# A change to a kernel

A Trainium2 kernel in Tile for eight cores. Each change is traced through the code before it is run; then its result is given, and at the end why.

## The reference

~~~python
import jax, jax.numpy as jnp
from jax import lax
import numpy as np
D_MODEL = 2048
BATCH = 1
SEQ = 512
DEPTH = 1
D_A = D_MODEL // 2
HEAD_SIZE = 64
N_HEADS_A = D_A // HEAD_SIZE
LORA_W = 64
LORA_A = 64
D_B = D_MODEL // 2
CONV_GROUPS = 16
CONV_WIDTH = 3
N_BRANCH = 2
RMS_EPS = 1e-6
GN_EPS = 64e-5
COLS_A = 3 * D_A + LORA_W + LORA_A
OFF_ZA = COLS_A
OFF_B = OFF_ZA + D_A
OFF_GATE = OFF_B + 4 * D_B
N_IN = OFF_GATE + N_BRANCH * D_MODEL
kernel_name = "hybrid_rwkv7_shortconv_gated_merge"
def rms_norm(x, g):
    xf = x.astype(jnp.float32)
    y = xf * lax.rsqrt(jnp.mean(xf * xf, axis=-1, keepdims=True) + RMS_EPS)
    return (y * g.astype(jnp.float32)).astype(x.dtype)
def shift_time(u, n):
    return jnp.pad(u, ((0, 0), (n, 0), (0, 0)))[:, : u.shape[1]]
def wkv7_scan(r, decay, k, v, kk, b):
    def step(S, inp):
        r_t, w_t, k_t, v_t, kk_t, b_t = inp
        sa = jnp.einsum('bhvk,bhk->bhv', S, -kk_t)
        S = (S * w_t[:, :, None, :]
             + sa[..., None] * b_t[:, :, None, :]
             + v_t[..., None] * k_t[:, :, None, :])
        y_t = jnp.einsum('bhvk,bhk->bhv', S, r_t)
        return S, y_t
    xs = (jnp.swapaxes(r, 0, 1), jnp.swapaxes(decay, 0, 1), jnp.swapaxes(k, 0, 1),
          jnp.swapaxes(v, 0, 1), jnp.swapaxes(kk, 0, 1), jnp.swapaxes(b, 0, 1))
    bsz, _, nh, n = r.shape
    S0 = jnp.zeros((bsz, nh, n, n), jnp.float32)
    _, y = lax.scan(step, S0, xs)
    return jnp.swapaxes(y, 0, 1)
def rwkv7_mix(pa, w0, w2, a0, a2, k_k, k_a, r_k, lnx_g, lnx_b):
    bsz, t, _ = pa.shape
    pa = pa.astype(jnp.float32)
    r = pa[..., :D_A]
    k = pa[..., D_A:2 * D_A]
    v = pa[..., 2 * D_A:3 * D_A]
    xw = pa[..., 3 * D_A:3 * D_A + LORA_W]
    xa = pa[..., 3 * D_A + LORA_W:]
    f = lambda p: p.astype(jnp.float32)
    w_log = -jax.nn.softplus(-(f(w0) + jnp.tanh(xw) @ f(w2))) - 0.5
    decay = jnp.exp(-jnp.exp(w_log))
    a = jax.nn.sigmoid(f(a0) + xa @ f(a2))
    hs = (bsz, t, N_HEADS_A, HEAD_SIZE)
    kk = (k * f(k_k)).reshape(hs)
    kk = kk / jnp.maximum(jnp.sqrt(jnp.sum(kk * kk, axis=-1, keepdims=True)), 1e-12)
    k = k * (1.0 + (a - 1.0) * f(k_a))
    r_h, k_h, v_h = r.reshape(hs), k.reshape(hs), v.reshape(hs)
    b_h = kk * a.reshape(hs)
    y = wkv7_scan(r_h, decay.reshape(hs), k_h, v_h, kk, b_h)
    mu = jnp.mean(y, axis=-1, keepdims=True)
    var = jnp.mean(jnp.square(y - mu), axis=-1, keepdims=True)
    y = ((y - mu) * lax.rsqrt(var + GN_EPS)).reshape(bsz, t, D_A) * f(lnx_g) + f(lnx_b)
    bonus = jnp.sum(r_h * k_h * f(r_k), axis=-1, keepdims=True) * v_h
    return y + bonus.reshape(bsz, t, D_A)
def short_conv_mix(pb, conv_w):
    bg = pb[..., :D_B]
    cg = pb[..., D_B:2 * D_B]
    hb = pb[..., 2 * D_B:]
    u = cg * hb
    y = conv_w[0] * shift_time(u, 2) + conv_w[1] * shift_time(u, 1) + conv_w[2] * u
    return bg * y
def setup_float32(seed: int = 0) -> dict:
    key = jax.random.key(0)
    ks = jax.random.split(key, 24)
    L, D = DEPTH, D_MODEL
    nrm = lambda k, s, sc: jax.random.normal(k, s, jnp.float32) * sc
    return {
        "x": nrm(ks[0], (BATCH, SEQ, D), 1.0),
        "c": nrm(ks[1], (BATCH, D), 1.0),
        "ada_w": nrm(ks[2], (L, D, 3 * D), 0.5 * D ** -0.5),
        "ada_b": nrm(ks[3], (L, 3 * D), 0.01),
        "pre_gain": 1.0 + nrm(ks[4], (L, D), 0.05),
        "post_gain": 1.0 + nrm(ks[5], (L, D), 0.05),
        "w_in": nrm(ks[6], (L, D, N_IN), D ** -0.5),
        "mu_shift": jax.random.uniform(ks[7], (L, COLS_A), jnp.float32),
        "w0": nrm(ks[8], (L, D_A), 1.0),
        "w2": nrm(ks[9], (L, LORA_W, D_A), 0.5 * LORA_W ** -0.5),
        "a0": nrm(ks[10], (L, D_A), 0.5),
        "a2": nrm(ks[11], (L, LORA_A, D_A), 0.5 * LORA_A ** -0.5),
        "k_k": 0.85 + nrm(ks[12], (L, D_A), 0.05),
        "k_a": 1.0 + nrm(ks[13], (L, D_A), 0.05),
        "r_k": nrm(ks[14], (L, N_HEADS_A, HEAD_SIZE), 0.1),
        "lnx_gain": 1.0 + nrm(ks[15], (L, D_A), 0.05),
        "lnx_bias": nrm(ks[16], (L, D_A), 0.01),
        "conv_w": nrm(ks[17], (L, CONV_WIDTH, D_B), CONV_WIDTH ** -0.5),
        "p_a": nrm(ks[18], (L, D_A, D), D_A ** -0.5),
        "p_b": nrm(ks[19], (L, D_B, D), D_B ** -0.5),
        "w_out": nrm(ks[20], (L, D, D), D ** -0.5),
    }
def reference_float32(x, c, ada_w, ada_b, pre_gain, post_gain, w_in, mu_shift, w0, w2, a0, a2,
              k_k, k_a, r_k, lnx_gain, lnx_bias, conv_w, p_a, p_b, w_out):
    D = D_MODEL
    c_act = jax.nn.silu(c)
    for l in range(DEPTH):
        mod = c_act @ ada_w[l] + ada_b[l]
        shift = mod[:, None, :D]
        scale = mod[:, None, D:2 * D]
        gate = mod[:, None, 2 * D:]
        h = rms_norm(x, pre_gain[l]) * (1.0 + scale) + shift
        proj = h @ w_in[l]
        pa = proj[..., :COLS_A]
        pa = pa + (shift_time(pa, 1) - pa) * mu_shift[l]
        z_a = proj[..., OFF_ZA:OFF_B]
        pb = proj[..., OFF_B:OFF_B + 3 * D_B]
        z_b = proj[..., OFF_B + 3 * D_B:OFF_GATE]
        g_a = proj[..., OFF_GATE:OFF_GATE + D]
        g_b = proj[..., OFF_GATE + D:]
        y_a = rwkv7_mix(pa, w0[l], w2[l], a0[l], a2[l], k_k[l], k_a[l], r_k[l],
                        lnx_gain[l], lnx_bias[l]).astype(x.dtype)
        y_a = (y_a * jax.nn.silu(z_a)) @ p_a[l]
        y_b = (short_conv_mix(pb, conv_w[l]) * jax.nn.silu(z_b)) @ p_b[l]
        m = jax.nn.sigmoid(g_a) * y_a + jax.nn.sigmoid(g_b) * y_b
        o = m @ w_out[l]
        x = x + gate * rms_norm(o, post_gain[l])
    return x
_drawn_inputs = setup_float32
def setup_float32(seed=0):
    import zlib
    import numpy as np
    out = dict(_drawn_inputs(seed))
    spreads = {}
    factors = {'ada_b': 4.421,
     'post_gain': 3.69,
     'w2': 3.985,
     'k_k': 36.959,
     'k_a': 4.656,
     'lnx_gain': 6.495,
     'lnx_bias': 51.062}
    for name, (base, spread) in spreads.items():
        noise = np.random.default_rng([zlib.crc32(name.encode()), seed]).standard_normal(out[name].shape)
        drawn = base * np.exp(spread * noise) if base else spread * noise
        out[name] = __import__('jax').numpy.asarray(drawn.astype(out[name].dtype))
    for name, factor in factors.items():
        out[name] = (out[name] * factor).astype(out[name].dtype)
    return out
def setup_inputs():
    return {k: jnp.asarray(v).astype(jnp.bfloat16) for k, v in setup_float32(0).items()}
def reference(**inputs):
    out = reference_float32(**{k: v.astype(jnp.float32) for k, v in inputs.items()})
    return jax.tree.map(lambda v: v.astype(jnp.bfloat16), out)
~~~

## The kernel

This version passes the check below.

~~~python
import concourse.bass as bass
from concourse import mybir
BF = mybir.dt.bfloat16
F32 = mybir.dt.float32
ALU = mybir.AluOpType
ACT = mybir.ActivationFunctionType
AX = mybir.AxisListType
KAP = 0.6065306597126334
ALL = ("core_a", "core_b", "hbm")
G = [list(range(8))]
def input_shard_spec():
    s1 = (None, ALL)
    return {
        "x": (None, None, ALL),
        "pre_gain": s1, "post_gain": s1,
        "w0": s1, "a0": s1, "k_k": s1, "k_a": s1,
        "lnx_gain": s1, "lnx_bias": s1,
        "r_k": (None, ALL, None),
        "w2": (None, None, ALL), "a2": (None, None, ALL),
        "conv_w": (None, None, ALL),
        "p_a": (None, None, ALL), "p_b": (None, None, ALL), "w_out": (None, None, ALL),
    }
def kernel(tc, ins, outs):
    nc = tc.nc
    out = outs[0]
    V, S, P, T = nc.vector, nc.scalar, nc.gpsimd, nc.tensor
    pid = nc.sync.partition_id()
    with tc.sbuf_pool(name="sb", bufs=1) as sb, \
         tc.sbuf_pool(name="rf", bufs=11) as rf, \
         tc.sbuf_pool(name="rb", bufs=7) as rb, \
         tc.sbuf_pool(name="cj", bufs=4) as cj, \
         tc.psum_pool(name="pj", bufs=3) as pj, \
         tc.psum_pool(name="sc", bufs=4) as sc, \
         tc.psum_pool(name="sm", bufs=1) as sm, \
         tc.sbuf_pool(name="mr", bufs=2) as mr:
        def t_(shape, dt, name):
            return sb.tile(shape, dt, name=name)
        def f_(name):
            return rf.tile([128, 512], F32, name=name, tag="rf")
        def b_(name):
            return rb.tile([128, 512], BF, name=name, tag="rb")
        TAGS = {"P1": "ta", "P8": "ta", "N4t": "ta", "X3": "ta", "T1": "tb", "T4": "tb", "X1": "tb",
                "T2": "tc", "TD": "tc", "X2": "tc", "P2": "td", "NN": "td", "P4": "te", "N2": "te"}
        def c_(shape, dt, name):
            return cj.tile(shape, dt, name=name, tag=TAGS.get(name[:-1], name[:-1]))
        def pjt():
            return pj.tile([128, 512], F32, name="pjt")
        def sct(shape):
            return sc.tile(shape, F32, name="sct")
        def smt(shape):
            return sm.tile(shape, F32, name="smt")
        def after(a, b):
            tc.add_manual_dep(a.ins, b.ins.name, mybir.DependencyInfo(mybir.DependencyClass.NoSync, mybir.DependencyReason.SCHED_ONLY), reason="queue order")
            return a
        SY = nc.sync
        wv = ins["w_in"].rearrange("l (ko p) n -> p (l ko) n", p=128)
        av = ins["ada_w"].rearrange("l (ko p) n -> p (l ko) n", p=128)
        mu, ab = ins["mu_shift"], ins["ada_b"]
        crow = t_([16, 128], BF, "crow")
        arow = t_([10, 128], BF, "arow")
        prow = t_([14, 128], BF, "prow")
        xs = t_([128, 4, 256], BF, "xs")
        ada = sb.tile([128, 2, 16, 256], BF, name="ada", tag="big1")
        l2 = t_([128, 128], BF, "l2")
        S.dma_start(out=xs[:], in_=ins["x"].rearrange("b (j p) d -> p (b j) d", p=128))
        SY.dma_start(out=crow[:], in_=ins["c"].rearrange("b (k p) -> (b k) p", p=128))
        def adal(q, k0, k1):
            return SY.dma_start(out=ada[:, q, k0:k1], in_=av[:, k0:k1, bass.ds(pid * 256 + q * 2048, 256)])
        adal(1, 0, 8)
        adal(0, 0, 8)
        for q in range(3):
            SY.dma_start(out=arow[4 + 2 * q:6 + 2 * q, :], in_=ab[:, bass.ds(pid * 256 + q * 2048, 256)].rearrange("l (i p) -> (l i) p", p=128))
        SY.dma_start(out=arow[0:2, :], in_=ins["pre_gain"].rearrange("l (i p) -> (l i) p", p=128))
        SY.dma_start(out=arow[2:4, :], in_=ins["post_gain"].rearrange("l (i p) -> (l i) p", p=128))
        SY.dma_start(out=prow[7:10, :], in_=mu[:, 0:3072].rearrange("l (s c) -> (l s) c", s=3)[:, bass.ds(pid * 128, 128)])
        warm = t_([128, 1], F32, "warm")
        V.memset(warm[:], 0.0)
        S.activation(warm[:], warm[:], ACT.Tanh)
        W = {}
        gate = [None]
        wlk = sb.tile([128, 4, 16, 128], BF, name="wlk", tag="big3")
        def gated(d):
            if gate[0] is not None:
                tc.add_manual_dep(d.ins, gate[0].ins.name, mybir.DependencyInfo(mybir.DependencyClass.Sync, mybir.DependencyReason.DATA), reason="after gather")
        def ld(o, i):
            gated(SY.dma_start(out=o, in_=i))
        def wload(name, off, n, dst=None, dyn=True):
            W[name] = t_([128, 16, n], BF, "w_" + name) if dst is None else dst
            for kh in range(2):
                ks = slice(kh * 8, kh * 8 + 8)
                ld(W[name][:, ks, :], wv[:, ks, bass.ds(pid * n + off, n)] if dyn else wv[:, ks, off:off + n])
        mhalf = t_([128, 8], F32, "mhalf")
        P.memset(mhalf[:], -0.5)
        def rpow(o, i):
            return P.tensor_tensor(out=o, in0=i, in1=mhalf[:, 0:i.shape[-1]], op=ALU.pow)
        ones = t_([128, 128], BF, "ones")
        V.memset(ones[:], 1.0)
        def sel(o, i, pat, op, base, cm):
            P.affine_select(out=o, in_=i, pattern=pat, compare_op=op, fill=0.0, base=base, channel_multiplier=cm)
        ident = t_([128, 128], BF, "ident")
        sel(ident[:], ones[:], [[-1, 128]], ALU.is_equal, 0, 1)
        for i, n in enumerate(["w0", "a0", "k_k", "k_a"]):
            P.dma_start(out=prow[i:i + 1, :], in_=ins[n][:, :])
        P.dma_start(out=prow[4:5, :], in_=ins["r_k"].rearrange("l h n -> l (h n)"))
        one5 = t_([128, 512], BF, "one5")
        V.memset(one5[:], 1.0)
        par = t_([128, 64], F32, "par")
        pr = lambda i: par[:, i:i + 1]
        pp = smt([128, 16])
        T.matmul(pp[:], lhsT=crow[:], rhs=ident[0:16, 0:16], start=True, stop=True)
        cth = t_([128, 16], F32, "cth")
        S.activation(cth[:], pp[:], ACT.Tanh, scale=0.5)
        chalf = t_([128, 16], F32, "chalf")
        V.tensor_scalar(out=chalf[:], in0=pp[:], scalar1=0.5, scalar2=None, op0=ALU.mult)
        cact = t_([128, 16], BF, "cact")
        V.scalar_tensor_tensor(out=cact[:], in0=cth[:], scalar=1.0, in1=chalf[:], op0=ALU.add, op1=ALU.mult)
        mU = t_([128, 2, 256], BF, "mU")
        sel(mU[:, 1, 0:128], ones[:], [[1, 128]], ALU.is_gt, 0, -1)
        sel(mU[:, 1, 128:256], ones[:], [[1, 128]], ALU.is_ge, 0, -1)
        mL = t_([128, 128], BF, "mL")
        sel(mL[:], ones[:], [[-1, 128]], ALU.is_gt, 0, 1)
        def blockmask(o, i, b):
            n = 128 // b
            sel(o, i, [[-b, n], [0, b]], ALU.is_ge, 0, 1)
            sel(o, o, [[b, n], [0, b]], ALU.is_ge, b - 1, -1)
        b16 = t_([128, 8, 16], BF, "b16")
        blockmask(b16[:], ones[:].rearrange("p (n b) -> p n b", b=16), 16)
        b16f = b16[:].rearrange("p n b -> p (n b)")
        b64 = t_([128, 2, 64], BF, "b64")
        blockmask(b64[:], ones[:].rearrange("p (n b) -> p n b", b=64), 64)
        b64f = b64[:].rearrange("p n b -> p (n b)")
        class Gather:
            def __init__(self, dsts):
                self.dsts = dsts
                self.cm = tc.collective(replica_groups=G, shared_outs=dsts, sems=len(dsts))
                self.cc = self.cm.__enter__()
                self.n = 0
            def __call__(self, dst, src, **pattern):
                cc, sem = self.cc, self.cc.sems[self.n]
                self.n += 1
                inc = cc.remote_dma_broadcast_einops(dst, src, remote_sem=sem, **(pattern or {"repeat": "R p f -> S p R f"}))
                cc.wait_inc(sem, inc, acquire=[dst])
                if self.n == len(self.dsts):
                    self.cm.__exit__(None, None, None)
        def ss_finish(g, tag):
            n = g.shape[-1]
            tot = t_([128, n], F32, "sst" + tag)
            V.tensor_reduce(out=tot[:], in_=g[:].rearrange("p r f -> p f r"), axis=AX.X, op=ALU.add)
            last = V.tensor_scalar(out=tot[:], in0=tot[:], scalar1=1.0 / 2048, scalar2=1e-6, op0=ALU.mult, op1=ALU.add)
            rs = t_([128, n], F32, "ssr" + tag)
            return rs, last, rpow(rs[:], tot[:])
        ssx = t_([128, 4], F32, "ssx")
        junk = t_([128, 256], BF, "junk")
        for j in (0, 2):
            S.activation(junk[:], xs[:, j], ACT.Square, accum_out=ssx[:, j:j + 1])
        junk2 = t_([128, 256], BF, "junk2")
        for j in (1, 3):
            gate[0] = V.scalar_tensor_tensor(out=junk2[:], in0=xs[:, j], scalar=1.0, in1=xs[:, j], op0=ALU.mult, op1=ALU.mult, accum_out=ssx[:, j:j + 1])
        for q, k0, k1 in ((1, 8, 16), (0, 8, 14), (0, 14, 16)):
            gated(adal(q, k0, k1))
        wl = t_([128, 2, 128], BF, "wl")
        ld(wl[:], wv[:, bass.ds(pid * 2, 2), 3072:3200])
        wload("k", 1024, 128, wlk[:, 1])
        hTt = sb.tile([128, 2, 8, 512], BF, name="hT", tag="big2")
        hT = [hTt[:, i] for i in range(2)]
        ssg = t_([128, 8, 4], F32, "ssgx")
        lpg = t_([128, 8, 65], BF, "lpg")
        lg = t_([128, 8, 64], BF, "lg")
        ag = Gather([ssg[:], hT[0], lpg[:], hT[1], lg[:]])
        ag(ssg[:], ssx[:])
        rsx, epsx, powx = ss_finish(ssg, "x")
        dg = sb.tile([128, 1040], BF, name="dg", tag="xr")[:, 0:512].rearrange("p (j c) -> p j c", j=4)
        for j in range(4):
            V.tensor_scalar(out=dg[:, j], in0=ident[:], scalar1=rsx[:, j:j + 1], scalar2=None, op0=ALU.mult)
        pp1 = smt([128, 10])
        T.matmul(pp1[:], lhsT=arow[:], rhs=ident[0:10, 0:10], start=True, stop=True)
        apar = t_([128, 10], F32, "apar")
        V.tensor_copy(apar[:], pp1[:])
        xps = [pj.tile([128, 2, 256], F32, name="pjt") for _ in range(2)]
        for j in range(4):
            for i in range(2):
                lastx = T.matmul(xps[j // 2][:, i, (j % 2) * 128:(j % 2) * 128 + 128], lhsT=xs[:, j, i * 128:(i + 1) * 128], rhs=dg[:, j], start=True, stop=True)
        mod = smt([128, 4])
        first = True
        for q, k0, k1 in ((1, 0, 8), (0, 0, 8), (1, 8, 16), (0, 8, 14), (0, 14, 16)):
                for i in range(2):
                    for k in range(k0, k1):
                        c = 2 * q + i
                        T.matmul(mod[:, c:c + 1], lhsT=ada[:, q, k, i * 128:(i + 1) * 128], rhs=cact[:, k:k + 1],
                                 start=first, stop=(k == 15), skip_group_check=True)
                        first = False
        modb = t_([128, 4], F32, "modb")
        after(V.tensor_add(modb[:], mod[:], apar[:, 4:8]), epsx)
        V.scalar_tensor_tensor(out=modb[:, 2:4], in0=modb[:, 2:4], scalar=1.0, in1=apar[:, 0:2], op0=ALU.add, op1=ALU.mult)
        hm = sb.tile([128, 2, 512], BF, name="hm", tag="hmm")
        for i in range(2):
            S.activation(hm[:, i, 0:256], xps[0][:, i], ACT.Identity, scale=modb[:, 2 + i:3 + i], bias=modb[:, i:i + 1])
            gate[0] = V.tensor_scalar(out=hm[:, i, 256:512], in0=xps[1][:, i], scalar1=modb[:, 2 + i:3 + i], scalar2=modb[:, i:i + 1], op0=ALU.mult, op1=ALU.add)
        P.dma_start(out=prow[5:6, :], in_=ins["lnx_gain"][:, :])
        P.dma_start(out=prow[6:7, :], in_=ins["lnx_bias"][:, :])
        P.dma_start(out=prow[10:11, :], in_=mu[:, 3072:3200])
        P.dma_start(out=prow[11:14, :], in_=ins["conv_w"].rearrange("l w c -> (l w) c"))
        pl = smt([128, 512])
        for i in range(2):
            T.matmul(pl[:], lhsT=wl[:, i], rhs=hm[:, i], start=(i == 0), stop=(i == 1))
        lpart = t_([128, 8, 65], BF, "lpart")
        V.memset(lpart[:, 0, 0:1], 0.0)
        S.copy(lpart[:, :, 1:65], pl[:].rearrange("p (q t) -> p q t", q=8))
        V.tensor_copy(lpart[:, 1:8, 0], pl[:, 63:511:64])
        ag(hT[0], hm[:, 0])
        ag(lpg[:], lpart[:], rearrange="R p S f -> S p R f")
        ag(hT[1], hm[:, 1])
        trig = ag.cc.triggers[-1]
        after(P.dma_start(out=l2[0:64, :], in_=ins["w2"].rearrange("l k c -> (l k) c")), trig)
        after(P.dma_start(out=l2[64:128, :], in_=ins["a2"].rearrange("l k c -> (l k) c")), trig)
        after(P.tensor_mul(mU[:, 0, 0:128], mU[:, 1, 0:128], b16f), trig)
        after(P.tensor_copy(mU[:, 0, 128:256], mU[:, 1, 128:256]), trig)
        mL2 = t_([128, 2, 128], BF, "mL2")
        after(P.tensor_mul(mL2[:, 0], mL[:], b16f), trig)
        after(P.tensor_sub(mL2[:, 1], mL[:], mL2[:, 0]), trig)
        b2 = t_([128, 2], BF, "b2")
        after(P.tensor_copy(b2[:], b64[:, :, 0]), trig)
        b2f = t_([128, 2], F32, "b2f")
        after(P.tensor_copy(b2f[:], b64[:, :, 0]), trig)
        pp2 = smt([128, 14])
        after(T.matmul(pp2[:], lhsT=prow[:], rhs=ident[0:14, 0:14], start=True, stop=True), lastx)
        par = t_([128, 14], F32, "par")
        after(V.tensor_copy(par[:], pp2[:]), gate[0])
        pr = lambda i: par[:, i:i + 1]
        dv = t_([128, 12], F32, "dv")
        V.tensor_scalar(out=dv[:, 0:4], in0=par[:, 7:11], scalar1=-1.0, scalar2=1.0, op0=ALU.mult, op1=ALU.add)
        V.tensor_scalar(out=dv[:, 4:6], in0=par[:, 0:2], scalar1=0.5, scalar2=None, op0=ALU.mult)
        V.tensor_scalar(out=dv[:, 6:7], in0=pr(3), scalar1=0.5, scalar2=None, op0=ALU.mult)
        V.tensor_scalar(out=dv[:, 7:8], in0=pr(3), scalar1=-0.5, scalar2=1.0, op0=ALU.mult, op1=ALU.add)
        V.tensor_scalar(out=dv[:, 8:11], in0=par[:, 4:7], scalar1=0.25, scalar2=None, op0=ALU.mult)
        rkm = t_([128, 128], BF, "rkm")
        V.tensor_scalar(out=rkm[:], in0=b64f, scalar1=dv[:, 8:9], scalar2=None, op0=ALU.mult)
        def proj(name, c0=0, t0=0, n=512, behind=None, halves=False, hook=None):
            ps = pj.tile([128, n], F32, name="pjt")
            order = [(r, i) for i in range(2) for r in range(8)] if halves else [(r, i) for r in range(8) for i in range(2)]
            for q, (r, i) in enumerate(order):
                mm_ = T.matmul(ps[:], lhsT=W[name][:, 2 * r + i, c0:c0 + 128], rhs=hT[i][:, r, t0:t0 + n], start=(q == 0), stop=(q == 15))
                if behind is not None:
                    after(mm_, behind)
                    behind = None
                if hook is not None and q == hook[0]:
                    behind = hook[1](mm_)
            proj.last = mm_
            return ps
        def shifted(name, mi, ps=None, new=f_, behind=None):
            if ps is None:
                ps = proj(name, behind=behind)
            tmp = f_("tmp_" + name)
            shifted.tmp = S.activation(tmp[:], ps[:], ACT.Identity, scale=dv[:, mi:mi + 1])
            o = new("sh_" + name)
            V.tensor_copy(o[:, 0:1], tmp[:, 0:1])
            shifted.out = V.scalar_tensor_tensor(out=o[:, 1:512], in0=ps[:, 0:511], scalar=pr(7 + mi), in1=tmp[:, 1:512], op0=ALU.mult, op1=ALU.add)
            return o
        r4 = lambda ap: ap.rearrange("p (j t) -> p j t", j=4)
        psl = t_([128, 65], F32, "psl")
        V.tensor_reduce(out=psl[:], in_=lpg[:].rearrange("p s t -> p t s"), axis=AX.X, op=ALU.add)
        ltm = t_([128, 64], F32, "ltm")
        S.activation(ltm[:], psl[:, 1:65], ACT.Identity, scale=dv[:, 3:4])
        lmy = t_([128, 64], BF, "lmy")
        V.scalar_tensor_tensor(out=lmy[:], in0=psl[:, 0:64], scalar=pr(10), in1=ltm[:], op0=ALU.mult, op1=ALU.add)
        gate[0] = S.activation(lmy[0:64], lmy[0:64], ACT.Tanh)
        wload("r", 0, 128, wlk[:, 2])
        wload("v", 2048, 128, wlk[:, 3])
        OB = 4224
        wc = sb.tile([128, 4, 16, 128], BF, name="wc", tag="wc")
        wload("cg", OB + 1024, 128, wc[:, 0])
        wload("hb", OB + 2048, 128, wc[:, 1])
        wload("zb", OB + 3072, 128, wc[:, 2])
        wload("bg", OB, 128, wc[:, 3])
        wload("za", 3200, 128)
        adg = sb.tile([128, 16, 256], BF, name="adg", tag="w2")
        ld(adg[:], av[:, :, bass.ds(pid * 256 + 4096, 256)])
        wload("gb", 8320 + 2048, 256)
        wload("ga", 8320, 256)
        pb_w = t_([128, 8, 256], BF, "pb_w")
        ld(pb_w[:], ins["p_b"].rearrange("l (k p) n -> p (l k) n", p=128))
        pa_w = t_([128, 8, 256], BF, "pa_w")
        ld(pa_w[:], ins["p_a"].rearrange("l (k p) n -> p (l k) n", p=128))
        wo = sb.tile([128, 16, 256], BF, name="wo", tag="w2")
        ld(wo[:], ins["w_out"].rearrange("l (k p) n -> p (l k) n", p=128))
        ag(lg[:], lmy[:])
        lgf = lg[:].rearrange("p r t -> p (r t)")
        pz = []
        def decay_rows(mm):
            for h in (0, 64):
                pz.append(sct([128, 512]))
                last = T.matmul(pz[-1][:], lhsT=l2[h:h + 64], rhs=lgf[h:h + 64], start=True, stop=True)
                if h == 0:
                    after(last, mm)
            return last
        psk = proj("k", halves=True, hook=(11, decay_rows))
        psz, psa = pz
        psr = proj("r", behind=proj.last)
        lastr = proj.last
        thw = f_("thw")
        S.activation(thw[:], psz[:], ACT.Tanh, scale=0.5, bias=dv[:, 4:5])
        tha = f_("tha")
        S.activation(tha[:], psa[:], ACT.Tanh, scale=0.5, bias=dv[:, 5:6])
        E = t_([128, 513], F32, "E")
        P.memset(E[:, 0:1], 0.0)
        V.tensor_tensor_scan(out=E[:, 1:513], data0=thw[:], data1=one5[:], initial=0.0, op0=ALU.add, op1=ALU.add)
        kx = shifted("k", 1, psk)
        ksq = b_("ksq")
        ksqi = S.activation(ksq[:], kx[:], ACT.Square, scale=pr(2))
        pn = smt([128, 4, 2])
        for j in range(4):
            lastn = after(T.matmul(pn[:, j], lhsT=ksq[:, j * 128:(j + 1) * 128], rhs=b2[:], start=True, stop=True), lastr)
        rn8 = t_([128, 8], F32, "rn8")
        V.tensor_scalar(out=rn8[:], in0=pn[:].rearrange("p a b -> p (a b)"), scalar1=1e-24, scalar2=None, op0=ALU.max)
        rnb = t_([128, 8], BF, "rnb")
        rpow(rnb[:], rn8[:])
        rnx = b_("rnx")
        V.tensor_copy(rnx[:].rearrange("p (a c) -> p a c", c=64), rnb[:].unsqueeze(2).to_broadcast([128, 8, 64]))
        mid = E[:, 64:513:128]
        midb = mid.unsqueeze(2).to_broadcast([128, 4, 128])
        Fm = f_("Fm")
        V.tensor_tensor(out=r4(Fm[:]), in0=r4(E[:, 1:513]), in1=midb, op=ALU.subtract)
        Fp = f_("Fp")
        V.tensor_tensor(out=r4(Fp[:]), in0=r4(E[:, 0:512]), in1=midb, op=ALU.subtract)
        xneg = f_("xneg")
        S.activation(xneg[:], Fm[:], ACT.Exp, scale=KAP / 2)
        xprv = f_("xprv")
        S.activation(xprv[:], Fp[:], ACT.Exp, scale=-KAP / 2)
        xpos = f_("xpos")
        S.activation(xpos[:], Fm[:], ACT.Exp, scale=-KAP / 2)
        dl = t_([128, 4], F32, "dl")
        V.tensor_sub(dl[:, 0:3], E[:, 192:513:128], E[:, 64:448:128])
        S.activation(dl[:, 0:3], dl[:, 0:3], ACT.Exp, scale=-KAP / 2)
        Bp = t_([128, 4, 2, 128], BF, "Bp")
        Kp = t_([128, 4, 2, 128], BF, "Kp")
        AR = t_([128, 4, 2, 128], BF, "AR")
        fac = f_("fac")
        S.activation(fac[:], tha[:], ACT.Identity, scale=dv[:, 6:7], bias=dv[:, 7:8])
        k2 = f_("k2")
        V.tensor_mul(k2[:], kx[:], fac[:])
        Kc = b_("Kc")
        V.tensor_mul(Kc[:], k2[:], xneg[:])
        rx = shifted("r", 0, psr)
        V.tensor_mul(AR[:, :, 1, :], r4(rx[:]), r4(xpos[:]))
        for h in range(2):
            S.activation(Kp[:, :, h, :], r4(Kc[:]), ACT.Identity, scale=b2f[:, h:h + 1])
        rn = sct([128, 512])
        def norm_rows(mm):
            for j in range(4):
                last = after(T.matmul(rn[:, j * 128:(j + 1) * 128], lhsT=rnx[:, j * 128:(j + 1) * 128], rhs=ident[:], start=True, stop=True), mm)
            return last
        psv = proj("v", behind=lastn, hook=(11, norm_rows))
        kk = f_("kk")
        V.scalar_tensor_tensor(out=kk[:], in0=kx[:], scalar=pr(2), in1=rn[:], op0=ALU.mult, op1=ALU.mult)
        V.scalar_tensor_tensor(out=AR[:, :, 0, :], in0=r4(kk[:]), scalar=-0.5, in1=r4(xprv[:]), op0=ALU.mult, op1=ALU.mult)
        bb = f_("bb")
        V.scalar_tensor_tensor(out=bb[:], in0=tha[:], scalar=1.0, in1=kk[:], op0=ALU.add, op1=ALU.mult)
        Bc = b_("Bc")
        V.tensor_mul(Bc[:], bb[:], xneg[:])
        for h in range(2):
            S.activation(Bp[:, :, h, :], r4(Bc[:]), ACT.Identity, scale=b2f[:, h:h + 1])
        vb = shifted("v", 2, psv, b_)
        rkb = b_("rkb")
        P.tensor_mul(rkb[:], rx[:], k2[:])
        pbn = smt([128, 512])
        T.matmul(pbn[:], lhsT=rkm[:], rhs=rkb[:], start=True, stop=True)
        bonT = t_([128, 512], BF, "bonT")
        V.tensor_tensor(out=bonT[:], in0=pbn[:], in1=vb[:], op=ALU.mult)
        ident2 = ident[:].unsqueeze(1).to_broadcast([128, 2, 128])
        Xq = {}
        def scan_tile(j):
            n = lambda s: s + str(j)
            js = slice(j * 128, (j + 1) * 128)
            X0 = c_([128, 2, 128], BF, n("X0"))
            tk = t_([128, 3, 128], BF, n("tk"))
            pt = sct([128, 4, 128])
            T.matmul(pt[:, 0], lhsT=AR[:, j, 0, :], rhs=ident[:], start=True, stop=True)
            T.matmul(pt[:, 1], lhsT=Bc[:, js], rhs=ident[:], start=True, stop=True)
            T.matmul(pt[:, 2], lhsT=Kc[:, js], rhs=ident[:], start=True, stop=True)
            T.matmul(pt[:, 3], lhsT=vb[:, js], rhs=ident[:], start=True, stop=True)
            S.copy(tk[:], pt[:, 1:4])
            S.copy(X0[:, :, 0:64], pt[:, 0].rearrange("p (h c) -> p h c", h=2))
            yield
            MX = t_([128, 2, 2, 256], BF, n("MX"))
            MB, MK = MX[:, :, 0], MX[:, :, 1]
            ARj = AR[:, j].rearrange("p a t -> p (a t)")
            for h in range(2):
                pm = sct([128, 2, 256])
                T.matmul(pm[:, 0], lhsT=Bp[:, j, h], rhs=ARj, start=True, stop=True)
                T.matmul(pm[:, 1], lhsT=Kp[:, j, h], rhs=ARj, start=True, stop=True)
                V.tensor_tensor(out=MX[:, h], in0=pm[:], in1=mU[:], op=ALU.mult)
            yield
            PM = c_([128, 2, 2, 128], BF, n("PM"))
            p3 = sct([128, 1, 2, 128])
            T.matmul(p3[:].rearrange("p a h t -> p (a h t)"), lhsT=AR[:, j, 0, :], rhs=Bp[:, j].rearrange("p h t -> p (h t)"), start=True, stop=True)
            V.tensor_tensor(out=PM[:], in0=p3[:].to_broadcast([128, 2, 2, 128]), in1=mL2[:].unsqueeze(2).to_broadcast([128, 2, 2, 128]), op=ALU.mult)
            P1, Mo = PM[:, 0], PM[:, 1]
            P1t = MB[:, :, 0:128]
            yield
            p4 = sct([128, 2, 64])
            for h in range(2):
                T.matmul(p4[:, h], lhsT=MK[:, h, 0:128], rhs=tk[:, 2, 64 * h:64 * h + 64], start=True, stop=True)
            S.copy(X0[:, :, 64:128], p4[:])
            yield
            T1 = c_([128, 2, 128], BF, n("T1"))
            V.tensor_tensor(out=T1[:], in0=P1t, in1=ident2, op=ALU.add)
            def square(Pn, Pt, nm, eng):
                ps = sct([128, 2, 2, 128])
                for h in range(2):
                    T.matmul(ps[:, 0, h], lhsT=Pt[:, h], rhs=Pn[:, h], start=True, stop=True)
                    T.matmul(ps[:, 1, h], lhsT=Pn[:, h], rhs=Pt[:, h], start=True, stop=True)
                o = c_([128, 2, 2, 128], BF, n(nm))
                (S.copy if eng == 0 else V.tensor_copy)(o[:], ps[:])
                return o[:, 0], o[:, 1]
            def one(L, R, nm, eng, addT=None):
                ps = sct([128, 2, R.shape[-1]])
                for h in range(2):
                    T.matmul(ps[:, h], lhsT=L[:, h], rhs=R[:, h], start=True, stop=True)
                o = c_([128, 2, R.shape[-1]], BF, n(nm))
                if addT is not None:
                    V.tensor_tensor(out=o[:], in0=ps[:], in1=addT, op=ALU.add)
                else:
                    (S.copy if eng == 0 else V.tensor_copy)(o[:], ps[:])
                return o[:]
            P2, P2t = square(P1, P1t, "P2", 0)
            yield
            P4, P4t = square(P2, P2t, "P4", 0)
            yield
            T2 = one(P2, T1[:], "T2", 1, T1[:])
            yield
            P8 = one(P4t, P4, "P8", 0)
            yield
            T4 = one(P4, T2, "T4", 1, T2)
            yield
            TD = one(P8, T4, "TD", 1, T4)
            yield
            ps = sct([128, 2, 2, 128])
            for h in range(2):
                T.matmul(ps[:, 0, h], lhsT=TD[:, h], rhs=Mo[:, h], start=True, stop=True)
                T.matmul(ps[:, 1, h], lhsT=Mo[:, h], rhs=TD[:, h], start=True, stop=True)
            NN = c_([128, 2, 2, 128], BF, n("NN"))
            S.copy(NN[:], ps[:])
            N1, N1t = NN[:, 0], NN[:, 1]
            yield
            N2, N2t = square(N1, N1t, "N2", 0)
            yield
            N4t = one(N2, N2t, "N4t", 0)
            yield
            X1 = one(TD, X0[:], "X1", 1)
            yield
            X2 = one(N4t, X1, "X2", 1, X1)
            yield
            X3 = one(N2t, X2, "X3", 1, X2)
            yield
            ps = sct([128, 2, 128])
            for h in range(2):
                T.matmul(ps[:, h], lhsT=N1t[:, h], rhs=X3[:, h], start=True, stop=True)
            Xf = t_([128, 2, 2, 64], BF, n("Xf"))
            V.tensor_tensor(out=Xf[:].rearrange("p a h c -> p h a c"), in0=ps[:].rearrange("p h (a c) -> p h a c", a=2), in1=X3.rearrange("p h (a c) -> p h a c", a=2), op=ALU.add)
            yield
            pg = sct([128, 128])
            T.matmul(pg[:], lhsT=Xf[:, 0].rearrange("p h c -> p (h c)"), rhs=tk[:, 0], start=True, stop=True)
            Gt = t_([128, 128], BF, n("Gt"))
            V.tensor_tensor(out=Gt[:], in0=pg[:], in1=b64f, op=ALU.mult)
            yield
            pq = sct([128, 128])
            for h in range(2):
                T.matmul(pq[64 * h:64 * h + 64], lhsT=Xf[:, 0, h], rhs=MB[:, h, 128:256], start=True, stop=True)
            Qt = t_([128, 128], BF, n("Qt"))
            V.tensor_tensor(out=Qt[:], in0=pq[:], in1=AR[:, j, 1, :], op=ALU.add)
            Xq[j] = (Xf, Gt, Qt, MB, MK, tk)
        gens = [scan_tile(j) for j in range(4)]
        live = list(gens)
        while live:
            for g in list(live):
                try:
                    next(g)
                except StopIteration:
                    live.remove(g)
        yt = []
        Sm = None
        for j in range(4):
            Xf, Gt, Qt, MB, MK, tk = Xq[j]
            py = sct([128, 128])
            for h in range(2):
                hs = slice(64 * h, 64 * h + 64)
                T.matmul(py[:, hs], lhsT=MK[:, h, 128:256], rhs=tk[:, 2, hs], start=(h == 0), stop=False, skip_group_check=True)
                T.matmul(py[:, hs], lhsT=MB[:, h, 128:256], rhs=Xf[:, 1, h], start=False, stop=(j == 0 and h == 1), skip_group_check=True)
            if j > 0:
                T.matmul(py[:], lhsT=Qt[:], rhs=Sm[:], start=False, stop=True, skip_group_check=True)
            st6 = c_([128, 2, 6], F32, "st%d" % j)
            mv = t_([128, 2, 2], F32, "mv%d" % j)
            for h in range(2):
                V.bn_stats(out=st6[:, h], in_=py[:, 64 * h:64 * h + 64])
                V.bn_aggr(out=mv[:, h], in_=st6[:, h])
            V.tensor_scalar(out=mv[:, :, 1], in0=mv[:, :, 1], scalar1=64e-5, scalar2=None, op0=ALU.add)
            rv = t_([128, 2], F32, "rv%d" % j)
            rpow(rv[:], mv[:, :, 1])
            yn = t_([128, 128], BF, "yn%d" % j)
            nm = t_([128, 2], F32, "nm%d" % j)
            V.scalar_tensor_tensor(out=nm[:], in0=mv[:, :, 0], scalar=-1.0, in1=rv[:], op0=ALU.mult, op1=ALU.mult)
            for h in range(2):
                hs = slice(64 * h, 64 * h + 64)
                S.activation(yn[:, hs], py[:, hs], ACT.Identity, scale=rv[:, h:h + 1], bias=nm[:, h:h + 1])
            yt.append(yn)
            if j < 3:
                pS = sct([128, 128])
                T.matmul(pS[:], lhsT=tk[:, 0], rhs=Xf[:, 1].rearrange("p h c -> p (h c)"), start=True, stop=False)
                T.matmul(pS[:], lhsT=tk[:, 1], rhs=tk[:, 2], start=False, stop=(j == 0))
                if j > 0:
                    T.matmul(pS[:], lhsT=ident[:], rhs=Sm[:], start=False, stop=False)
                    T.matmul(pS[:], lhsT=Gt[:], rhs=Sm[:], start=False, stop=True)
                Sm = t_([128, 128], BF, "Sm%d" % j)
                V.scalar_tensor_tensor(out=Sm[:], in0=pS[:], scalar=dl[:, j:j + 1], in1=b64f, op0=ALU.mult, op1=ALU.mult)
        PIECES = [(0, 128), (128, 128), (256, 128), (384, 128)]
        u = t_([128, 514], F32, "u")
        P.memset(u[:, 0:2], 0.0)
        ygt = sb.tile([128, 8, 1024], BF, name="ygt", tag="big1")
        mgt = sb.tile([128, 8, 1024], BF, name="mgt", tag="big3")
        mmt = sb.tile([128, 1024], BF, name="mmt", tag="hmm")
        os_ = t_([128, 4, 256], F32, "os")
        sso = t_([128, 4], F32, "sso")
        def silu2(name, t0, n):
            ps = proj(name, 0, t0, n)
            th = f_("th_" + name)
            S.activation(th[:, 0:n], ps[:], ACT.Tanh, scale=0.5)
            o = b_("si_" + name)
            V.scalar_tensor_tensor(out=o[:, 0:n], in0=th[:, 0:n], scalar=1.0, in1=ps[:], op0=ALU.add, op1=ALU.mult)
            return o
        gp = t_([128, 256], F32, "gp")
        def gate_row():
            pgt = smt([128, 2])
            for i in range(2):
                for k in range(16):
                    T.matmul(pgt[:, i:i + 1], lhsT=adg[:, k, i * 128:(i + 1) * 128], rhs=cact[:, k:k + 1], start=(i + k == 0), stop=(k == 15), skip_group_check=True)
            gch = t_([128, 2], F32, "gch")
            V.tensor_add(gch[:], pgt[:], apar[:, 8:10])
            V.tensor_mul(gch[:], gch[:], apar[:, 2:4])
            gd = t_([128, 2, 128], BF, "gd")
            for i in range(2):
                V.tensor_scalar(out=gd[:, i], in0=ident[:], scalar1=gch[:, i:i + 1], scalar2=None, op0=ALU.mult)
            pgp = smt([128, 256])
            T.matmul(pgp[:], lhsT=ones[:], rhs=gd[:].rearrange("p i c -> p (i c)"), start=True, stop=True)
            S.copy(gp[:], pgp[:])
        def conv(t0, n):
            pcg = proj("cg", 0, t0, n)
            cg = f_("cg")
            S.copy(cg[:, 0:n], pcg[:])
            phb = proj("hb", 0, t0, n)
            V.tensor_mul(u[:, 2 + t0:2 + t0 + n], phb[:], cg[:, 0:n])
            c1 = f_("c1")
            S.activation(c1[:, 0:n], u[:, 2 + t0:2 + t0 + n], ACT.Identity, scale=pr(13))
            V.scalar_tensor_tensor(out=c1[:, 0:n], in0=u[:, 1 + t0:1 + t0 + n], scalar=pr(12), in1=c1[:, 0:n], op0=ALU.mult, op1=ALU.add)
            V.scalar_tensor_tensor(out=c1[:, 0:n], in0=u[:, t0:t0 + n], scalar=pr(11), in1=c1[:, 0:n], op0=ALU.mult, op1=ALU.add)
            zb = silu2("zb", t0, n)
            pbg = proj("bg", 0, t0, n)
            V.scalar_tensor_tensor(out=c1[:, 0:n], in0=c1[:, 0:n], scalar=0.25, in1=pbg[:], op0=ALU.mult, op1=ALU.mult)
            yms = []
            for p0, pn in PIECES:
                ym = t_([128, 2, pn], BF, "ym%d" % p0)
                V.tensor_mul(ym[:, 1], c1[:, p0:p0 + pn], zb[:, p0:p0 + pn])
                yms.append(ym)
            return yms, silu2("za", t0, n)
        def ya(t0, n, ym, za):
            pc = sct([128, n])
            for j in range(t0 // 128, (t0 + n) // 128):
                T.matmul(pc[:, j * 128 - t0:(j + 1) * 128 - t0], lhsT=yt[j][:], rhs=ident[:], start=True, stop=True)
            yw = mr.tile([128, n], F32, name="yw", tag="mt")
            V.scalar_tensor_tensor(out=yw[:], in0=pc[:], scalar=dv[:, 9:10], in1=bonT[:, t0:t0 + n], op0=ALU.mult, op1=ALU.add)
            V.scalar_tensor_tensor(out=ym[:, 0], in0=yw[:], scalar=dv[:, 10:11], in1=za[:, t0:t0 + n], op0=ALU.add, op1=ALU.mult)
            yg = ygt[:, :, 2 * t0:2 * t0 + 2 * n]
            agt(yg, ym[:].rearrange("p a t -> p (a t)"))
        def gates(t0, n):
            th = []
            for g in ("gb", "ga"):
                th.append([])
                for i in range(2):
                    ps = proj(g, i * 128, t0, n)
                    tg = t_([128, n], BF, "tg_%s%d_%d" % (g, i, t0))
                    S.activation(tg[:], ps[:], ACT.Tanh, scale=0.5)
                    th[-1].append(tg)
            return th
        def merge(t0, n, th, o):
            mm = mmt[:, 2 * t0:2 * t0 + 2 * n]
            for i in range(2):
                parts = []
                for a, wt, g in ((1, pb_w, th[0][i]), (0, pa_w, th[1][i])):
                    ps = sct([128, n])
                    for r in range(8):
                        T.matmul(ps[:], lhsT=wt[:, r, i * 128:(i + 1) * 128], rhs=ygt[:, r, 2 * t0 + a * n:2 * t0 + (a + 1) * n], start=(r == 0), stop=(r == 7))
                    tmp = mr.tile([128, n], F32, name="mt%d" % a, tag="mt")
                    V.scalar_tensor_tensor(out=tmp[:, 0:n], in0=g[:, o:o + n], scalar=1.0, in1=ps[:], op0=ALU.add, op1=ALU.mult)
                    parts.append(tmp)
                V.tensor_add(mm[:, i * n:(i + 1) * n], parts[0][:, 0:n], parts[1][:, 0:n])
            agt(mgt[:, :, 2 * t0:2 * t0 + 2 * n], mm)
        def outp(j):
            ps = sct([128, 256])
            p0, pn = [p for p in PIECES if p[0] <= j * 128 < p[0] + p[1]][0]
            for k in range(16):
                r, i = k // 2, k % 2
                c = 2 * p0 + i * pn + j * 128 - p0
                T.matmul(ps[:], lhsT=mgt[:, r, c:c + 128], rhs=wo[:, k], start=(k == 0), stop=(k == 15))
            S.activation(junk[:], ps[:], ACT.Square, accum_out=sso[:, j:j + 1])
            return ps
        def gated_o(j, ps):
            return V.tensor_tensor(out=os_[:, j], in0=ps[:], in1=gp[:], op=ALU.mult)
        res = sb.tile([128, 1040], BF, name="res", tag="xr")[:, 0:1024].rearrange("p (j c) -> p j c", j=4)
        rg = sb.tile([128, 8, 1024], BF, name="rg", tag="wc")
        FIN = [(0, 1), (1, 2), (2, 3), (3, 4)]
        def send_ss(f):
            j0, j1 = FIN[f]
            agt(sgs[f][:], sso[:, j0:j1])
        def rstd(f):
            return ss_finish(sgs[f], "o%d" % f)[0]
        def finish(f, rso):
            j0, j1 = FIN[f]
            for j in range(j0, j1):
                last = V.scalar_tensor_tensor(out=res[:, j], in0=os_[:, j], scalar=rso[:, j - j0:j - j0 + 1], in1=xs[:, j], op0=ALU.mult, op1=ALU.add)
            agt(rg[:, :, j0 * 256:j1 * 256], res[:, j0:j1].rearrange("p j c -> p (j c)"))
            for j in range(j0, j1):
                SY.dma_start(out=out[0, j * 128:(j + 1) * 128, :].rearrange("p (r c) -> p r c", r=8), in_=rg[:, :, j * 256:(j + 1) * 256])
            return last
        sgs = [t_([128, 8, b - a], F32, "ssg%d" % a) for a, b in FIN]
        rgs = [rg[:, :, a * 256:b * 256] for a, b in FIN]
        agt = Gather([t[:, :, 2 * t0:2 * t0 + 2 * n] for t in (ygt, mgt) for t0, n in PIECES] + [t[:] for t in sgs] + rgs)
        yms, za = conv(0, 512)
        th0 = gates(0, 256)
        gate_row()
        for (t0, n), ym in zip(PIECES, yms):
            ya(t0, n, ym, za)
        th1 = gates(256, 256)
        merge(0, 128, th0, 0)
        merge(128, 128, th0, 128)
        merge(256, 128, th1, 0)
        po = outp(0)
        gated_o(0, po)
        send_ss(0)
        r0 = rstd(0)
        merge(384, 128, th1, 128)
        last = finish(0, r0)
        po = outp(1)
        after(gated_o(1, po), last)
        send_ss(1)
        r1 = rstd(1)
        po = outp(2)
        send_ss(2)
        last = finish(1, r1)
        after(gated_o(2, po), last)
        r2 = rstd(2)
        po = outp(3)
        send_ss(3)
        last = finish(2, r2)
        after(gated_o(3, po), last)
        finish(3, rstd(3))
~~~

## The check

Each version is built for the chip and then run in the instruction-level simulator with its race detector on. The run must end, and the outputs must be finite and agree with the reference within bounds. A version can fail by a data race, a semaphore race, a deadlock, NaN or inf, wrong values, a read of memory that it has not written, or a refusal by the build. The simulator fills memory that was never written with NaN and refuses most reads of bytes that still belong to an earlier tile. Tile gives a tile its slot at its first write; tiles of one tag take their slots in the order in which the code first writes them, while other ready work may be reordered; a deadlock over slots is found when the kernel is built.

## Change 1, to the kernel above

~~~diff
--- before.py
+++ after.py
@@ -26,7 +26,7 @@
     V, S, P, T = nc.vector, nc.scalar, nc.gpsimd, nc.tensor
     pid = nc.sync.partition_id()
     with tc.sbuf_pool(name="sb", bufs=1) as sb, \
-         tc.sbuf_pool(name="rf", bufs=11) as rf, \
+         tc.sbuf_pool(name="rf", bufs=4) as rf, \
          tc.sbuf_pool(name="rb", bufs=7) as rb, \
          tc.sbuf_pool(name="cj", bufs=4) as cj, \
          tc.psum_pool(name="pj", bufs=3) as pj, \
@@ -169,7 +169,7 @@
         ag = Gather([ssg[:], hT[0], lpg[:], hT[1], lg[:]])
         ag(ssg[:], ssx[:])
         rsx, epsx, powx = ss_finish(ssg, "x")
-        dg = sb.tile([128, 1040], BF, name="dg", tag="xr")[:, 0:512].rearrange("p (j c) -> p j c", j=4)
+        dg = t_([128, 4, 128], BF, "dg")
         for j in range(4):
             V.tensor_scalar(out=dg[:, j], in0=ident[:], scalar1=rsx[:, j:j + 1], scalar2=None, op0=ALU.mult)
         pp1 = smt([128, 10])
@@ -285,6 +285,7 @@
         ld(wo[:], ins["w_out"].rearrange("l (k p) n -> p (l k) n", p=128))
         ag(lg[:], lmy[:])
         lgf = lg[:].rearrange("p r t -> p (r t)")
+        pt8 = sb.tile([128, 8, 512], F32, name="pt8", tag="pt")
         pz = []
         def decay_rows(mm):
             for h in (0, 64):
@@ -297,9 +298,9 @@
         psz, psa = pz
         psr = proj("r", behind=proj.last)
         lastr = proj.last
-        thw = f_("thw")
+        thw = pt8[:, 0]
         S.activation(thw[:], psz[:], ACT.Tanh, scale=0.5, bias=dv[:, 4:5])
-        tha = f_("tha")
+        tha = pt8[:, 1]
         S.activation(tha[:], psa[:], ACT.Tanh, scale=0.5, bias=dv[:, 5:6])
         E = t_([128, 513], F32, "E")
         P.memset(E[:, 0:1], 0.0)
@@ -318,15 +319,15 @@
         V.tensor_copy(rnx[:].rearrange("p (a c) -> p a c", c=64), rnb[:].unsqueeze(2).to_broadcast([128, 8, 64]))
         mid = E[:, 64:513:128]
         midb = mid.unsqueeze(2).to_broadcast([128, 4, 128])
-        Fm = f_("Fm")
+        Fm = pt8[:, 2]
         V.tensor_tensor(out=r4(Fm[:]), in0=r4(E[:, 1:513]), in1=midb, op=ALU.subtract)
-        Fp = f_("Fp")
+        Fp = pt8[:, 3]
         V.tensor_tensor(out=r4(Fp[:]), in0=r4(E[:, 0:512]), in1=midb, op=ALU.subtract)
-        xneg = f_("xneg")
+        xneg = pt8[:, 4]
         S.activation(xneg[:], Fm[:], ACT.Exp, scale=KAP / 2)
-        xprv = f_("xprv")
+        xprv = pt8[:, 5]
         S.activation(xprv[:], Fp[:], ACT.Exp, scale=-KAP / 2)
-        xpos = f_("xpos")
+        xpos = pt8[:, 6]
         S.activation(xpos[:], Fm[:], ACT.Exp, scale=-KAP / 2)
         dl = t_([128, 4], F32, "dl")
         V.tensor_sub(dl[:, 0:3], E[:, 192:513:128], E[:, 64:448:128])
@@ -334,9 +335,9 @@
         Bp = t_([128, 4, 2, 128], BF, "Bp")
         Kp = t_([128, 4, 2, 128], BF, "Kp")
         AR = t_([128, 4, 2, 128], BF, "AR")
-        fac = f_("fac")
+        fac = pt8[:, 0]
         S.activation(fac[:], tha[:], ACT.Identity, scale=dv[:, 6:7], bias=dv[:, 7:8])
-        k2 = f_("k2")
+        k2 = pt8[:, 7]
         V.tensor_mul(k2[:], kx[:], fac[:])
         Kc = b_("Kc")
         V.tensor_mul(Kc[:], k2[:], xneg[:])
@@ -350,10 +351,10 @@
                 last = after(T.matmul(rn[:, j * 128:(j + 1) * 128], lhsT=rnx[:, j * 128:(j + 1) * 128], rhs=ident[:], start=True, stop=True), mm)
             return last
         psv = proj("v", behind=lastn, hook=(11, norm_rows))
-        kk = f_("kk")
+        kk = pt8[:, 2]
         V.scalar_tensor_tensor(out=kk[:], in0=kx[:], scalar=pr(2), in1=rn[:], op0=ALU.mult, op1=ALU.mult)
         V.scalar_tensor_tensor(out=AR[:, :, 0, :], in0=r4(kk[:]), scalar=-0.5, in1=r4(xprv[:]), op0=ALU.mult, op1=ALU.mult)
-        bb = f_("bb")
+        bb = pt8[:, 3]
         V.scalar_tensor_tensor(out=bb[:], in0=tha[:], scalar=1.0, in1=kk[:], op0=ALU.add, op1=ALU.mult)
         Bc = b_("Bc")
         V.tensor_mul(Bc[:], bb[:], xneg[:])
@@ -518,8 +519,8 @@
         ygt = sb.tile([128, 8, 1024], BF, name="ygt", tag="big1")
         mgt = sb.tile([128, 8, 1024], BF, name="mgt", tag="big3")
         mmt = sb.tile([128, 1024], BF, name="mmt", tag="hmm")
-        os_ = t_([128, 4, 256], F32, "os")
-        sso = t_([128, 4], F32, "sso")
+        osf = t_([128, 4, 129], F32, "osf")
+        osb = osf[:].rearrange("p j c -> p (j c)").bitcast(BF).rearrange("p (j c) -> p j c", j=4)
         def silu2(name, t0, n):
             ps = proj(name, 0, t0, n)
             th = f_("th_" + name)
@@ -600,30 +601,27 @@
                 r, i = k // 2, k % 2
                 c = 2 * p0 + i * pn + j * 128 - p0
                 T.matmul(ps[:], lhsT=mgt[:, r, c:c + 128], rhs=wo[:, k], start=(k == 0), stop=(k == 15))
-            S.activation(junk[:], ps[:], ACT.Square, accum_out=sso[:, j:j + 1])
-            return ps
-        def gated_o(j, ps):
-            return V.tensor_tensor(out=os_[:, j], in0=ps[:], in1=gp[:], op=ALU.mult)
-        res = sb.tile([128, 1040], BF, name="res", tag="xr")[:, 0:1024].rearrange("p (j c) -> p j c", j=4)
-        rg = sb.tile([128, 8, 1024], BF, name="rg", tag="wc")
-        FIN = [(0, 1), (1, 2), (2, 3), (3, 4)]
-        def send_ss(f):
-            j0, j1 = FIN[f]
-            agt(sgs[f][:], sso[:, j0:j1])
-        def rstd(f):
-            return ss_finish(sgs[f], "o%d" % f)[0]
-        def finish(f, rso):
-            j0, j1 = FIN[f]
-            for j in range(j0, j1):
-                last = V.scalar_tensor_tensor(out=res[:, j], in0=os_[:, j], scalar=rso[:, j - j0:j - j0 + 1], in1=xs[:, j], op0=ALU.mult, op1=ALU.add)
-            agt(rg[:, :, j0 * 256:j1 * 256], res[:, j0:j1].rearrange("p j c -> p (j c)"))
-            for j in range(j0, j1):
-                SY.dma_start(out=out[0, j * 128:(j + 1) * 128, :].rearrange("p (r c) -> p r c", r=8), in_=rg[:, :, j * 256:(j + 1) * 256])
-            return last
-        sgs = [t_([128, 8, b - a], F32, "ssg%d" % a) for a, b in FIN]
-        rgs = [rg[:, :, a * 256:b * 256] for a, b in FIN]
-        agt = Gather([t[:, :, 2 * t0:2 * t0 + 2 * n] for t in (ygt, mgt) for t0, n in PIECES] + [t[:] for t in sgs] + rgs)
+            S.activation(junk[:], ps[:], ACT.Square, accum_out=osf[:, j, 128:129])
+            V.tensor_tensor(out=osb[:, j, 0:256], in0=ps[:], in1=gp[:], op=ALU.mult)
+            agt(og[:, :, j * 258:(j + 1) * 258], osb[:, j])
+        og = sb.tile([128, 8, 1032], BF, name="og", tag="wc")
+        ogf = og[:].rearrange("p r c -> p (r c)").bitcast(F32).rearrange("p (r c) -> p r c", r=8)
+        xg = sb.tile([128, 8, 1024], BF, name="xg", tag="pt")
+        def finish(j, res):
+            rso = ss_finish(ogf[:, :, j * 129 + 128:j * 129 + 129], "o%d" % j)[0]
+            ov = og[:, :, j * 258:j * 258 + 256]
+            xv = xg[:, :, j * 256:(j + 1) * 256]
+            rv = res[:, j].rearrange("p (r c) -> p r c", r=8)
+            V.scalar_tensor_tensor(out=rv[:, 0:3], in0=ov[:, 0:3], scalar=rso[:], in1=xv[:, 0:3], op0=ALU.mult, op1=ALU.add)
+            for a, b in ((3, 5), (5, 8)):
+                S.activation(rv[:, a:b], ov[:, a:b], ACT.Identity, scale=rso[:])
+            for a, b in ((3, 5), (5, 8)):
+                V.tensor_tensor(out=rv[:, a:b], in0=rv[:, a:b], in1=xv[:, a:b], op=ALU.add)
+            for q, a, b in ((SY, 0, 1280), (SY, 1280, 2048)) if j == 3 else ((SY, 0, 2048),):
+                q.dma_start(out=out[0, j * 128:(j + 1) * 128, a:b], in_=res[:, j, a:b])
+        agt = Gather([xg[:]] + [t[:, :, 2 * t0:2 * t0 + 2 * n] for t in (ygt, mgt) for t0, n in PIECES] + [og[:, :, j * 258:(j + 1) * 258] for j in range(4)])
         yms, za = conv(0, 512)
+        agt(xg[:], xs[:].rearrange("p j c -> p (j c)"))
         th0 = gates(0, 256)
         gate_row()
         for (t0, n), ym in zip(PIECES, yms):
@@ -632,23 +630,13 @@
         merge(0, 128, th0, 0)
         merge(128, 128, th0, 128)
         merge(256, 128, th1, 0)
-        po = outp(0)
-        gated_o(0, po)
-        send_ss(0)
-        r0 = rstd(0)
+        outp(0)
         merge(384, 128, th1, 128)
-        last = finish(0, r0)
-        po = outp(1)
-        after(gated_o(1, po), last)
-        send_ss(1)
-        r1 = rstd(1)
-        po = outp(2)
-        send_ss(2)
-        last = finish(1, r1)
-        after(gated_o(2, po), last)
-        r2 = rstd(2)
-        po = outp(3)
-        send_ss(3)
-        last = finish(2, r2)
-        after(gated_o(3, po), last)
-        finish(3, rstd(3))
+        res = sb.tile([128, 4, 2048], BF, name="res", tag="big1")
+        outp(1)
+        finish(0, res)
+        outp(2)
+        finish(1, res)
+        outp(3)
+        finish(2, res)
+        finish(3, res)
~~~

### Trace

1. Hunks in order.
 - `rf` goes from 11 slots to 4.
 - `dg` leaves tag `xr` for its own 1 KiB tile.
 - `pt8` `[128,8,512]` F32 (tag `pt`) replaces thw, tha, Fm, Fp, xneg, xprv, xpos, k2. fac reuses plane 0, kk plane 2, bb plane 3.
 - `os_` and `sso` become `osf` `[128,4,129]` F32 with a BF16 view `osb`.
 - `outp` now broadcasts each 258-column row set into `og` (tag `wc`).
 - `xg` (tag `pt`) gathers `xs`.
 - `finish` works on full rows in `res` (tag `big1`) and stores them.
 - The Gather list and the tail order are rewritten.

2. SBUF space, bytes per partition. Removed: seven `rf` slots 7×2048 = 14336, `xr` 2080, `os_` 4096, `sso` 16, four `ssg` tiles 4×32 = 128, together 20656. Added: `dg` 1024, `pt` 16384, `osf` 2064, and `wc` grows from 16384 to `og`'s 8×1032×2 = 16512, i.e. 128, together 19600. `res` is 4×2048×2 = 16384, equal to `ada` and `ygt` in `big1`; `xg` is 8×1024×2 = 16384, equal to `pt8`. The net is 1056 bytes less, so the change cannot run out of space where the earlier one fitted.

3. Can four `rf` slots deadlock? The remaining first writes run tmp_k, sh_k, tmp_r, sh_r, tmp_v, cg, c1, th_zb, th_za, then none, since `gates` uses `t_`. After the first four, tmp_v needs one slot: tmp_k is free once `shifted.out` of k has read it, which needs no later `rf` tile. kx ends at `kk`, rx at `P.tensor_mul(rkb[:], rx[:], k2[:])`; neither needs tmp_v (`psv` itself is a `pj` tile). cg then takes a slot of tmp_k, tmp_r or kx; c1 lives through conv beside th_zb. At most four are live in code order, so every wait is on a reader that can run.

4. Plane reuse in `pt8`. Does `fac = pt8[:, 0]` destroy thw too early? thw's only reader is `V.tensor_tensor_scan(... data0=thw[:] ...)`, written before fac's activation, so the WAR is a tracked dependency from Vector to Scalar. kk overwrites Fm after xneg and xpos read it; bb overwrites Fp after xprv read it. tha (plane 1) is still whole when `bb` reads it, and k2 has plane 7 to itself until rkb. Each plane is written before it is read under its new name. Indexing the AP again, as in `Fm[:]`, matches `hT[i][:, r, ...]`. All values stay F32.

5. `xg` in tag `pt`. Its data come with the broadcast `agt(xg[:], xs[:]...)` after `conv`. Could a peer write into `pt8` while it is still read? `xg` is in `shared_outs`, the same mechanism under which `rg` took the `wc` bytes that conv reads. The internals of `tc.collective` are not printed; the declared list does include `xg`, so no printed line leaves it out.

6. Count of gather calls. `sems=len(dsts)` is 1+4+4+4 = 13. Calls: xg is 0, the four `ya` are 1..4, merges 0,128,256 are 5..7, outp(0) is 8, merge(384) is 9, outp(1..3) are 10..12. The call at n=12 makes n=13 and runs `__exit__`. Call 8 writes og0 where dsts[8] is mgt3; does that cross a semaphore? Each call uses its own `cc.sems[self.n]` for both the broadcast and the wait, and passes its own `dst` to `acquire`; the list position of the destination is not used. Every semaphore carries one broadcast.

7. Packed row. `osf` flat is 516 fp32, or 1032 bf16, so j has 258. For j=0, bf16 columns 0..255 are fp32 words 0..127, and word 128 is columns 256..257, the sum. For j=3 the sum is word 515, columns 1030..1031. `S.activation(... accum_out=osf[:, j, 128:129])` fills the last word and `V.tensor_tensor(out=osb[:, j, 0:256] ...)` the rest, so all 516 bytes sent are written. On the receiving side `ogf` has 516 words per r, and `j*129+128` is the same word; the offset 516j bytes is a multiple of 4, which meets the Trainium skill's element-start rule on its SBUF page. Both writes and the broadcast's read are on one tile through a bitcast; the byte ranges do not overlap between the two engines, and the read covers both.

8. PSUM in `outp`. Scalar reads `ps` and Vector reads the same bank. The Trainium skill's PSUM page says two engines on one bank and quadrant collide, reads included. Both accesses are to one `sct` tile, and Tile serialises same-bank pairs of engines within a tensor. The removed `after(gated_o(1, po), last)` edges were NoSync queue order, so no data wait went with them.

9. `finish`. `ss_finish` takes g of `[128,8,1]`, n=1, reduces over r into F32, then pow on GpSimd, all in SBUF. Column check: `xg[p,r,j*256+c]` is core r's x at row j*128+p, column r*256+c, and `rv` splits 2048 as r=8 by 256, so both match `out`'s columns. Vector covers r 0..2; Scalar writes 3..4 and 5..7, and Vector adds x in place after them. The j=3 cut at 1280 is 5×256. All 2048 columns are written before each store. Gate `gp` is applied per column on the owner before the broadcast, as before.

10. `res` in `big1` after `ygt`. First write is in finish(0); ygt's last readers are merge(384)'s matmuls, emitted earlier. Might the open collective hold ygt until its exit at outp(3)? Even so, outp(1..3) read `mgt`, `wo`, `gp` and write `osf`, `og`; nothing there needs finish, so other ready work could proceed and free it.

11. Precision. The product o·gate is now BF16 before the scale, and the Scalar part rounds again before the add: about two extra roundings of 2^-9 relative on one term, beside a BF16 output. The exact bound is not printed; this is small.

12. Weighing. No certain fault was found. The riskiest new access is the remote write of `xg` over `pt8`, closed by `Gather([xg[:]] + ...)` and by all pt8 readers lying before it; next is the bitcast view of `osf`, whose bytes line up. The forecast is that it passes.

Verdict before the run: it passes the check (chance of passing: 82 in 100).

### Result

The version produced NaN or inf.

~~~text
concourse.bass_interp.WorkerFailure: Worker process crashed during simulation: 1 (exit code 1), 3 (exit code 1), 6 (exit code 1), 8 (exit code 1)
Worker 1 raised bass_rust.NonfiniteError: osf_1040 has 1 nan elements, 0.0030281007751937986%
(The other workers' errors are in this exception's `raised`, and on stderr.)
~~~

## Trying a fix

The message, worker 1's only, finds one NaN element in `osf_1040`, 0.0030281% of those read: 1/33024, and 33024 is 128×258. That is the BF16 source `osb[:, j]` of `agt(og[:, :, j * 258:(j + 1) * 258], osb[:, j])`, which the change introduced. Columns 256 and 257 of the row are not BF16 values but the halves of the fp32 sum of squares that `accum_out=osf[:, j, 128:129]` wrote. Its low half holds arbitrary mantissa bits, and read as BF16 some patterns are NaN although the sum is finite. Trace step 7 checked bytes, not the type they are read as. The broadcast must carry F32 words: a pair of finite BF16 values is a finite fp32, since its upper half supplies the exponent. Typing `og` F32 mends source, destination and shared list together.

~~~diff
--- before.py
+++ after.py
@@ -604,11 +604,11 @@
             S.activation(junk[:], ps[:], ACT.Square, accum_out=osf[:, j, 128:129])
             V.tensor_tensor(out=osb[:, j, 0:256], in0=ps[:], in1=gp[:], op=ALU.mult)
-            agt(og[:, :, j * 258:(j + 1) * 258], osb[:, j])
-        og = sb.tile([128, 8, 1032], BF, name="og", tag="wc")
-        ogf = og[:].rearrange("p r c -> p (r c)").bitcast(F32).rearrange("p (r c) -> p r c", r=8)
+            agt(og[:, :, j * 129:(j + 1) * 129], osf[:, j])
+        og = sb.tile([128, 8, 516], F32, name="og", tag="wc")
+        ogb = og[:].rearrange("p r c -> p (r c)").bitcast(BF).rearrange("p (r c) -> p r c", r=8)
         xg = sb.tile([128, 8, 1024], BF, name="xg", tag="pt")
         def finish(j, res):
-            rso = ss_finish(ogf[:, :, j * 129 + 128:j * 129 + 129], "o%d" % j)[0]
-            ov = og[:, :, j * 258:j * 258 + 256]
+            rso = ss_finish(og[:, :, j * 129 + 128:j * 129 + 129], "o%d" % j)[0]
+            ov = ogb[:, :, j * 258:j * 258 + 256]
             xv = xg[:, :, j * 256:(j + 1) * 256]
             rv = res[:, j].rearrange("p (r c) -> p r c", r=8)
@@ -620,5 +620,5 @@
             for q, a, b in ((SY, 0, 1280), (SY, 1280, 2048)) if j == 3 else ((SY, 0, 2048),):
                 q.dma_start(out=out[0, j * 128:(j + 1) * 128, a:b], in_=res[:, j, a:b])
-        agt = Gather([xg[:]] + [t[:, :, 2 * t0:2 * t0 + 2 * n] for t in (ygt, mgt) for t0, n in PIECES] + [og[:, :, j * 258:(j + 1) * 258] for j in range(4)])
+        agt = Gather([xg[:]] + [t[:, :, 2 * t0:2 * t0 + 2 * n] for t in (ygt, mgt) for t0, n in PIECES] + [og[:, :, j * 129:(j + 1) * 129] for j in range(4)])
         yms, za = conv(0, 512)
         agt(xg[:], xs[:].rearrange("p j c -> p (j c)"))
~~~

Each row now leaves as 129 fp32 words, all finite, and no instruction reads half of the sum as BF16: `ov` stops at column 256. `og` keeps 8×516×4 = 16512 bytes, and the 13 calls and semaphores stay. The F32 gather follows the pattern that `ssg` already used. What remains is a later fault that the stop hid, in `res` over `big1`, in `xg` over `pt8`, or in the extra BF16 rounding; none looks likely. Chance of passing: 87 in 100.

The patched version passed the check.

The run confirms that typing `og` and the send as F32 removes the NaN and that the values agree; no chip ran the patched version. The same bytes reach the same places, so the patch only quiets the check, and gives up neither overlap nor any part of the change. The two hunks ran together, so neither is proven alone. "The broadcast must carry F32 words" is too strong: an F32 send for the sum alone, as `sso` had, would also do.

## Why change 1 failed

The rule, seen in the message, is that the checker judges an operand's values at the access dtype, for a copy between cores too. Before the change `sso` was sent as F32, apart from any BF16 data, so no send showed half of an fp32 word.

On a chip the send copies bytes between equal dtypes and the F32 view restores the sum, so only the checker objects (not run).

The trace in hindsight. Step 7 went wrong. It found that column 256 onward is the sum ("word 128 is columns 256..257, the sum") and that "all 516 bytes sent are written", then closed on alignment and coverage. It assumed that a copy does not care what values its operand shows. The check rejects NaN on the way as well as in the outputs. A low half has an all-ones exponent field in about 1 case of 256, and 128 partitions, 4 sends and 8 cores give 4096 such halves, so a NaN somewhere was almost certain.

Step 12 named the bitcast view as the next risk but dismissed it because its "bytes line up". The space sum, the call count, the plane reuse and the column arithmetic recount correctly.

To carry over. When a change packs an fp32 value into a tile and sends or reads it through a BF16 bitcast, check what the fp32's low half can read as at that dtype under a simulator that rejects NaN, as well as offsets and written bytes.
